# A change to a kernel

A Trainium2 kernel in raw Bass. Each change is traced through the code before it is run; then its result is given, and at the end why.

## The inputs

From the reference program:

~~~python
D_MODEL = 1024
BATCH = 1
SEQ = 1024
DEPTH = 1
CHUNK = 64
Q_BLOCK = 128
D_MIX = D_MODEL
GLA_WIDTH = D_MIX // 2
GLA_HEADS = 4
GLA_DV = GLA_WIDTH // GLA_HEADS
GLA_DK = GLA_DV // 2
GLA_LOWRANK = 16
GLA_TAU = 16.0
DIFF_WIDTH = D_MIX - GLA_WIDTH
DIFF_HEADS = 4
DIFF_DV = DIFF_WIDTH // DIFF_HEADS
DIFF_DQK = DIFF_DV // 2
ROPE_DIM = DIFF_DQK // 4
ROPE_THETA = 500000.0
MEM_LEN = 256
CROSS_HEADS = 4
CROSS_DH = D_MODEL // CROSS_HEADS
EPS = 1e-6
GLA_QK = GLA_HEADS * GLA_DK
DIFF_QK = DIFF_HEADS * 2 * DIFF_DQK
IN_SPLITS = (GLA_QK, GLA_QK, GLA_WIDTH, GLA_WIDTH, GLA_LOWRANK,
             DIFF_QK, DIFF_QK, DIFF_WIDTH, DIFF_WIDTH)
D_IN = 2 * GLA_QK + 2 * GLA_WIDTH + GLA_LOWRANK + 2 * DIFF_QK + 2 * DIFF_WIDTH
kernel_name = "hybrid_gla_diffattn_parallel_heads"
_drawn_inputs = setup_inputs
def setup_inputs(seed: int = 0) -> dict:
    key = jax.random.key(seed)
    ks = jax.random.split(key, 24)
    f32 = jnp.float32
    nrm = lambda k, shape, scale: jax.random.normal(k, shape, f32) * scale
    x = jax.random.normal(ks[0], (BATCH, SEQ, D_MODEL), f32)
    mem = jax.random.normal(ks[1], (BATCH, MEM_LEN, D_MODEL), f32)
    start = jax.random.randint(ks[2], (BATCH, 1), 0, 1024, dtype=jnp.int32)
    positions = (start + jnp.arange(SEQ, dtype=jnp.int32)[None, :]).astype(jnp.int32)
    return {
        "x": x,
        "mem": mem,
        "positions": positions,
        "norm_mix_w": 1.0 + nrm(ks[3], (DEPTH, D_MODEL), 0.02),
        "w_in": nrm(ks[4], (DEPTH, D_MODEL, D_IN), D_MODEL ** -0.5),
        "w_alpha2": nrm(ks[5], (DEPTH, GLA_LOWRANK, GLA_QK), GLA_LOWRANK ** -0.5),
        "b_alpha2": nrm(ks[6], (DEPTH, GLA_QK), 0.1),
        "gla_norm_w": 1.0 + nrm(ks[7], (DEPTH, GLA_DV), 0.02),
        "lam_q1": nrm(ks[8], (DEPTH, DIFF_DQK), 0.1),
        "lam_k1": nrm(ks[9], (DEPTH, DIFF_DQK), 0.1),
        "lam_q2": nrm(ks[10], (DEPTH, DIFF_DQK), 0.1),
        "lam_k2": nrm(ks[11], (DEPTH, DIFF_DQK), 0.1),
        "diff_norm_w": 1.0 + nrm(ks[12], (DEPTH, DIFF_DV), 0.02),
        "w_out": nrm(ks[13], (DEPTH, D_MIX, D_MODEL), D_MIX ** -0.5),
        "norm_cross_w": 1.0 + nrm(ks[14], (DEPTH, D_MODEL), 0.02),
        "norm_mem_w": 1.0 + nrm(ks[15], (DEPTH, D_MODEL), 0.02),
        "w_cq": nrm(ks[16], (DEPTH, D_MODEL, D_MODEL), D_MODEL ** -0.5),
        "w_ckv": nrm(ks[17], (DEPTH, D_MODEL, 2 * D_MODEL), D_MODEL ** -0.5),
        "w_co": nrm(ks[18], (DEPTH, D_MODEL, D_MODEL), D_MODEL ** -0.5),
        "final_norm_w": 1.0 + nrm(ks[19], (D_MODEL,), 0.02),
    }
def setup_inputs(seed=0):
    import zlib
    import numpy as np
    out = dict(_drawn_inputs(seed))
    spreads = {}
    factors = {'norm_mix_w': 3.011,
     'b_alpha2': 3.294,
     'gla_norm_w': 7.163,
     'lam_k1': 8.0,
     'lam_q2': 8.0,
     'diff_norm_w': 8.0,
     'norm_cross_w': 8.0,
     'norm_mem_w': 8.0,
     'final_norm_w': 2.838}
    for name, (base, spread) in spreads.items():
        noise = np.random.default_rng([zlib.crc32(name.encode()), seed]).standard_normal(out[name].shape)
        drawn = base * np.exp(spread * noise) if base else spread * noise
        out[name] = __import__('jax').numpy.asarray(drawn.astype(out[name].dtype))
    for name, factor in factors.items():
        out[name] = (out[name] * factor).astype(out[name].dtype)
    return out
~~~

## The kernel

This version passes the check below. Parts that the changes do not touch are left out, as marked.

~~~python
import math
from contextlib import ExitStack
import numpy as np
from concourse import mybir
F32 = mybir.dt.float32
F32R = mybir.dt.float32r
BF16 = mybir.dt.bfloat16
I32 = mybir.dt.int32
U32 = mybir.dt.uint32
ALU = mybir.AluOpType
ACT = mybir.ActivationFunctionType
AX = mybir.AxisListType
P = 128
S, D, M = 1024, 1024, 256
TT, KT, MT = S // P, D // P, M // P
EPS = 1e-6
CH = 64
GH, GDK, GDV, RANK = 4, 64, 128, 16
# ... lines 19 to 22 left out
NPAIR = GH // 2
GC = P
# ... lines 25 to 30 stand in the diff
NRAW = 4
NSTAGE = 4
# ... lines 33 to 36 left out
NK = [KT // 2 if kind in ("x", "y") else KT for kind, *_ in GROUPS]
W0 = [sum(NK[:g]) for g in range(len(NK) + 1)]
GROUP_AT = [g for g, n in enumerate(NK) for _ in range(n)]
# ... lines 40 to 49 left out
    slot, before, holder = [], [], {}
# ... lines 51 to 63 left out
OPENED = 3
# ... lines 65 to 82 left out
def stages():
# ... lines 84 to 89 left out
    plan = [("zeros",), *normed(0), *normed(1), ("sq", 2), *busy(0, 24), ("tr", 0, 0), ("pos",), ("scale", 2), ("tr", 0, 1)]
# ... lines 91 to 93 left out
    plan += [("G0", 0, 0), *normed(6), ("G0", 0, 1), ("z", 0), ("w", 4), *normed(7), ("gate", 0), *tr(4)]
# ... lines 95 to 97 left out
    plan += [("ga", 1), *normed(TT), ("w", 11), ("G0", 1, 0), ("z", 1), ("w", 12), ("ang",), ("gate", 1), ("G0", 1, 1)]
    plan += [*normed(TT + 1), ("G0", 1, 2), *tr(TT), ("w", 13), ("gsum", 1), ("G0", 1, 3), ("w", 14)]
    plan += [("G0", 1, 4), *tr(TT + 1), ("gexp", 1), ("w", 15), ("gdec", 1), ("G0", 1, 5), ("glaprep",), ("qk", 0)]
    plan += [("G0", 1, 6), ("kdT", 0), ("G0", 1, 7), ("sin",)] + [("G0e", 1, c) for c in range(4)]
# ... lines 102 to 107 stand in the diff
        if s + 1 < GLA_STEPS:
            plan.extend([("qk", s + 1), ("projb", s + 1)])
            plan.extend([("kdT", s + 1)] if new_states(s + 1) else [])
        passed = [("ofin", s - 1)] if s else []
# ... lines 112 to 114 left out
            plan.append(("o", s))
        else:
# ... lines 117 to 123 stand in the diff
        more = [("loadm", (n + 2) % TT, (n + 2) // TT)] if n + 2 < 2 * TT else []
        return [("MT", n % TT, n // TT), *more]
    last = DIFF_STEPS - 1
    n_turned = 0
    plan.extend([("S", 0), ("max", 0), ("E", 0), ("comb", 0)])
    plan.extend([("proja", GLA_STEPS + 2), ("TQK", 1), ("proj", GLA_STEPS + 2)])
    for i in range(last):
        plan.append(("S", i + 1))
        plan.append(("max", i + 1))
        plan.extend([("pvvar", i - 1)] if i else [])
        plan.extend(turned_maps(i))
        split = GLA_STEPS + i + 3 in PROJ_SPLIT
        if i + 2 < DIFF_STEPS and not split:
            plan.append(("TQK", i + 2))
        plan.extend([("pvfin", i - 1)] if i else [])
        plan.extend([("E", i + 1), ("comb", i + 1)])
        plan.extend([("loadm", 0, 0), ("loadm", 1, 0)] if i == DIFF_STEPS - TT - 4 else [])
        if split:
            plan.extend([("proja", GLA_STEPS + i + 3), ("TQK", i + 2)])
        if i + 3 < DIFF_STEPS:
            if i + 3 > DIFF_STEPS - TT and not split:
                plan.append(("proja", GLA_STEPS + i + 3))
                plan.extend(turned_tile(n_turned))
                n_turned += 1
            plan.append(("proj", GLA_STEPS + i + 3))
# ... lines 149 to 164 stand in the diff
        plan.extend(more)
        if n_turned < 2 * TT:
            plan.extend(turned_tile(n_turned))
            n_turned += 1
# ... lines 169 to 178 left out
    assert n_turned == 2 * TT
# ... lines 180 to 225 left out
    last = XH - 1
# ... lines 227 to 235 left out
    last = 2 * XH - 1
# ... lines 237 to 284 left out
        elif stage[0] in ("Q", "K"):
            n = place[(stage[0] + "e", *stage[1:])]
        return plan[n]
    after = {}
    for g in range(2, len(use)):
        before = use[g - 1]
# ... lines 291 to 331 left out
    for stage in plan:
# ... lines 333 to 339 left out
NTH = {}
# ... lines 341 to 343 left out
def at(kind, *which):
    return NTH[(kind, *which)]
def rings(kinds):
    out = {}
    for stage in PLAN:
        if stage[0] in kinds:
# ... lines 350 to 364 stand in the diff
PJ_BANKS = (0, 2, 3, 1)
# ... lines 366 to 368 left out
SPLIT = rings({"Ke", "V", "Qe"})
MIXED = rings({"O"})
SPLIT_Y = rings({"ya"})
SUMMED_Y = {stage: n for n, stage in enumerate(
    stage for stage in PLAN if stage[0] == "ysum" and stage[1] in ("s3", "s2"))}
def late_banks():
    bank = {stage: PJ_BANKS[n % 4] for stage, n in PJ.items()}
    for c, b in enumerate((0, 0, 0, 2, 3, 0, 2, 3)):
        bank[("K", c)] = b
# ... lines 378 to 384 left out
    before, held = {}, {}
    for stage in PLAN:
        if stage[0] in ("Ka", "Qa"):
            stage = (stage[0][0], *stage[1:])
        if stage in PJ and stage not in before:
# ... lines 390 to 395 left out
    for stage in PLAN:
        if stage[0] in kinds:
# ... lines 398 to 402 left out
    for stage in PJ:
# ... lines 404 to 409 left out
def wait(eng, sem, value):
    if value > 0:
        eng.wait_ge(sem, value)
def build(nc, a, out):
    with ExitStack() as ctx:
        def sb(name, shape, dt=F32, stack=ctx):
            return stack.enter_context(nc.sbuf_tensor(name, shape, dt))
        def sem(name):
            return ctx.enter_context(nc.semaphore(name))
# ... lines 419 to 423 left out
        rows = ExitStack()
        mixT = sb("mixT", [P, KT, S], F32, rows)
# ... lines 426 to 456 left out
        rs_o = sb("rs_o", [P, 2, 2])
# ... lines 458 to 470 left out
        part1 = ExitStack()
        memT_hi = sb("memT_hi", [P, KT, M], F32R, part1)
# ... lines 473 to 478 stand in the diff
        zone_z = ExitStack()
        q_dec = sb("q_dec", [P, NPAIR, S], F32, zone_z)
        k_inv = sb("k_inv", [P, NPAIR, S], F32, zone_z)
        k_end = sb("k_end", [P, NPAIR, S], F32, zone_z)
        zone_z.close()
        qkT_hi = sb("qkT_hi", [P, 2, S], F32R, part1)
        qkT_lo = sb("qkT_lo", [P, 2, S], F32R, part1)
        prob = sb("prob", [P, 2, S], F32, part1)
        zone_a = ExitStack()
        stage_in = sb("stage_in", [P, NSTAGE, D], F32, zone_a)
# ... lines 489 to 529 left out
        prT_lo = sb("prT_lo", [P, TT, P], F32R, part1)
        part1.close()
        rows = ExitStack()
# ... lines 533 to 537 left out
        cpT_hi = sb("cpT_hi", [P, MT, 512], F32R)
        cpT_lo = sb("cpT_lo", [P, MT, 512], F32R)
        tile_b = sb("tile_b", [P, D])
        x_res = sb("x_res", [P, TT, D])
        cv_hi = sb("cv_hi", [P, MT, D], F32R)
        cv_lo = sb("cv_lo", [P, MT, D], F32R)
        sb("above_prT", [P, 256])
        rows = ExitStack()
        late_sum = sb("late_sum", [P, KT // 2, 4 * P], F32, rows)
        late_part = sb("late_part", [P, TT // 2, WC], F32, rows)
        rows.close()
# ... lines 549 to 555 stand in the diff
        d_ga = sem("gate_weights_loaded")
        d_wa2 = sem("gate_second_weights_loaded")
        d_lam = sem("lambda_vectors_loaded")
        pos_dve, vec_pe, vec_dve = sem("position_rows"), sem("vectors_turned"), sem("vectors_ready")
        d_stage = [sem(f"input_tile_loaded{j}") for j in range(NSTAGE)]
        d_raw = [sem(f"weight_loaded{j}") for j in range(NRAW)]
        d_mixg = [sem(f"gla_mix_stored{j}") for j in range(2)]
        d_mixd = [sem(f"diff_mix_stored{j}") for j in range(4)]
        d_tile = [sem(f"mixed_tile_loaded{j}") for j in range(2)]
        d_xres = [sem(f"residual_loaded{j}") for j in range(TT)]
        d_fw = sem("final_weights_loaded")
        d_out = sem("out_stored")
        pool_c = sem("pool_consts")
# ... lines 569 to 588 left out
        o_pe, o_sum, o_act, o_dve, o_pool, of_dve = (sem(n) for n in (
            "gla_out_pe", "gla_out_summed", "gla_out_squares", "gla_out_var", "gla_out_rsqrt", "gla_out_done"))
        ring_pe, ring_act, ring_dve = sem("turned_pe"), sem("turned_hi"), sem("turned_lo")
        tq_pe, tq_act, tq_dve = sem("diff_qkT_pe"), sem("diff_qkT_hi"), sem("diff_qkT_lo")
        s_pe, s_max, s_act, s_dve = sem("scores_pe"), sem("scores_max"), sem("scores_exp"), sem("maps_combined")
        pv_pe, pv_sum, pv_act, pv_dve, pv_pool, pf_dve = (sem(n) for n in (
            "pv_pe", "pv_summed", "pv_squares", "pv_var", "pv_rsqrt", "pv_done"))
        pr_pe, pr_act, pr_dve = sem("late_proj_pe"), sem("late_proj_hi"), sem("late_proj_done")
# ... lines 597 to 604 left out
        yp_dve = sem("late_right_rows_added")
        xs_dve = sem("left_rows_added")
# ... lines 607 to 612 stand in the diff
        part_dve = sem("parts_added")
        n_act, n_dve, n_pool = sem("res_squares"), sem("res_var"), sem("res_rsqrt")
# ... lines 615 to 647 left out
        def cols(t, n=1):
            return slice(t * P, (t + n) * P)
# ... lines 650 to 653 left out
        def out_block(which, t, n=1):
            k, c = {"a11": (0, 4 + t), "a12": (4, 4 + t), "a21": (0, t), "a22": (4, t)}[which]
            return slice(k, k + 4), cols(c, n)
        def raw_block(which, t, n=1):
# ... lines 658 to 674 left out
        def late_block(which, t, n=1):
            rows, k = {"a11": (mixT, 0), "a12": (mixT, 4), "a21": (mixT_sum, 0), "a22": (mixT_sum, 4)}[which]
            return rows[:, k:k + 4, 4 * P + t * P:4 * P + (t + n) * P]
        def late_operand(p, t):
            src = (late_block("a11", t), late_block("a12", t), late_sum[:, :, cols(t)], late_block("a11", t),
                   late_block("a22", t), late_block("a21", t), late_block("a11", t))[p]
            rows = slice(4 * (p % 2), 4 * (p % 2) + 4)
            return src, actT_hi[:, rows, cols(t)], actT_lo[:, rows, cols(t)]
        def late_evicted(p, t):
            return y_dve, 4 * (p - 1) + t + 1
        def mixed_kept(half, h):
            return kept_act, MIXED[("O", half, h, 1)] + 1
# ... lines 687 to 694 left out
        def input_bank(t, kk):
            return banks[2 * (t % 2) + kk]
# ... lines 697 to 702 stand in the diff
            if kind == "T":
                i, g = w
                n = min(4, i % TT + 1 - 4 * g)
                ps = ps[:, 0:n * P].rearrange("p (j c) -> p j c", j=n)
                return prT_hi[:, 4 * g:4 * g + n, :], prT_lo[:, 4 * g:4 * g + n, :], ps
# ... lines 708 to 714 stand in the diff
            c = cols(i % TT)
            return qkT_hi[:, :, c], qkT_lo[:, :, c], banks[TQK_BANK[i]][:, 0:256].rearrange("p (j c) -> p j c", j=2)
        def late_job(stage):
            kind, *w = stage
            ps = banks[LATE_BANK[stage]]
            if kind == "K":
                return ck_hi[:, w[0], :], ck_lo[:, w[0], :], ps[:, 0:M], None
            if kind == "V":
                c = slice(WC * w[0], WC * w[0] + WC)
# ... lines 724 to 744 left out
        def _(sp):
            def load_input(t):
                src = a["x"][0, cols(t), :] if t < TT else a["mem"][0, cols(t - TT), :]
                sp.dma_start(stage_in[:, t % NSTAGE, :], src).then_inc(d_stage[t % NSTAGE], 16)
            def load_weight(n):
                if n < W0[-1]:
                    src, _ = weight_tile(n)
                    kind, *which = GROUPS[GROUP_AT[n]]
                    made, no = PRODUCT_WEIGHTS[kind][which[0]] if kind in ("x", "y") else ("", 0)
                    if made == "s":
                        sp.wait_ge(d_sum[kind][int(no)], 16 * len(OUT_SUMS[int(no)]))
# ... lines 756 to 758 left out
                    sp.dma_start(dst, src).then_inc(d_raw[n % NRAW], 16)
# ... lines 760 to 769 left out
            ):
                sp.dma_start(dst, src).then_inc(d_vec, 16)
# ... lines 772 to 774 left out
            sp.dma_start(ga_raw[:, :, :],
# ... lines 776 to 778 left out
            for r in range(0, 6 * RANK, RANK):
                sp.dma_start(wa2[r:r + RANK, :], a["w_alpha2"][0]).then_inc(d_wa2, 16)
            for stage in PLAN:
                kind, *w = stage
                if kind == "tr" and w[1] == 1 and w[0] + NSTAGE < TT + MT:
                    sp.wait_ge(tr_pe, at("tr", w[0], 1))
                    load_input(w[0] + NSTAGE)
                elif kind == "w":
                    if w[0] + NRAW < W0[-1]:
                        sp.wait_ge(w_dve, w[0] + 1)
                        load_weight(w[0] + NRAW)
# ... lines 790 to 810 stand in the diff
                elif kind == "fin":
                    sp.wait_ge(fo_dve, at("fin", w[0]))
                    sp.dma_start(out[0, cols(w[0]), :], x_res[:, w[0], :]).then_inc(d_out, 16)
                elif kind == "end":
                    t = w[0]
                    sp.wait_ge(fo_dve, TT - 3 + t)
                    sp.dma_start(out[0, cols(t), WC:D], x_res[:, t, WC:D]).then_inc(d_out, 16)
            sp.wait_ge(d_out, 16 * (TT + 2))
        @block.gpsimd
        def _(pool):
# ... lines 821 to 831 left out
            for stage in PLAN:
# ... lines 833 to 875 left out
                elif kind == "asum" and stage not in SUMMED:
# ... lines 877 to 882 left out
                    else:
                        pool.wait_ge(xa_dve, SPLIT_X[("xa", 3, t + 1)] + 1)
                        pool.wait_ge(ring_raw, RELOAD[("MT", 5 + t, 1)] + 1)
# ... lines 886 to 921 left out
        def _(act):
# ... lines 923 to 934 left out
            def copy(dst, src, scale=1.0):
                return act.activation(dst, src, ACT.Copy, scale=scale)
            for stage in PLAN:
# ... lines 938 to 946 left out
                elif kind == "tr":
                    hi, _ = input_dest(*w)
                    act.wait_ge(tr_pe, at(*stage))
                    ps = input_bank(*w).rearrange("p (j c) -> p j c", j=4)
                    copy(hi, ps).then_inc(tr_act, 1)
                elif kind == "w":
                    n = w[0]
                    act.wait_ge(d_raw[n % NRAW], 16 * (n // NRAW + 1))
                    wait(act, w_used, SLOT_BEFORE[n] + 1)
# ... lines 956 to 960 left out
                    _, scale = weight_tile(n)
# ... lines 962 to 984 left out
                elif kind == "qk":
# ... lines 986 to 994 left out
                    copy(k_hi[:, s % 2, :], k_inv[:, p, cols(t)]).then_inc(qk_act, 1)
                elif kind == "kdT":
# ... lines 997 to 1000 left out
                    copy(ke_hi[:, s % 2, :], kd_bank(s)[:, 0:P]).then_inc(kd_act, 1)
# ... lines 1002 to 1010 left out
                elif kind == "sc":
# ... lines 1012 to 1015 left out
                    copy(sc_hi[:, :, :], sc_f[:, :, :]).then_inc(sc_act, 1)
# ... lines 1017 to 1029 left out
                elif kind == "proj":
# ... lines 1031 to 1034 left out
                    wait(act, tq_pe, i - 1)
                    copy(qk_tok[:, i % 2, :, ROPE:DQK],
                         ps[:, 0:256].rearrange("p (j c) -> p j c", j=4)[:, :, ROPE:DQK])
                    wait(act, pv_pe, i - NV + TT)
                    copy(dv2[:, i % NV, 0, :], ps[:, 256:384])
                    act.wait_ge(pj_dve, s)
                    act.activation(tanh_g[:, 0:P], ps[:, 384:512], ACT.Tanh, scale=0.5).then_inc(pj_act, 1)
                elif kind == "TQK":
# ... lines 1043 to 1047 left out
                    wait(act, s_pe, i)
                    hi, _, ps = query_keys(i)
                    copy(hi, ps).then_inc(tq_act, 1)
                elif kind == "X" and w[0] == 0:
                    act.wait_ge(*matmuls_done(stage))
                    act.wait_ge(w_used, X_W0)
# ... lines 1054 to 1064 stand in the diff
                    if p in (0, 6):
                        act.wait_ge(ring_raw, RELOAD[("MT", 4 + t, p // 6)] + 1)
# ... lines 1067 to 1070 left out
                    src, hi, _ = operand(p, t)
                    copy(hi, src).then_inc(xa_act, 1)
                elif kind in ("T", "HT", "PT"):
                    act.wait_ge(ring_pe, TR[stage] + 1)
                    if stage == ("T", 0, 0):
                        act.wait_ge(of_dve, GLA_STEPS)
                    elif kind == "T":
                        act.wait_ge(pv_pe, w[0])
                    elif kind == "HT":
# ... lines 1080 to 1089 left out
                    hi, _, ps = ring_job(stage)
                    copy(hi, ps).then_inc(ring_act, 1)
                elif kind == "E":
# ... lines 1093 to 1095 left out
                    if i:
                        act.wait_ge(ring_pe, TR[("T", i - 1, (i - 1) % TT // 4)] + 1)
# ... lines 1098 to 1109 left out
                elif kind == "O":
                    half, h, d = w
# ... lines 1112 to 1115 left out
                    copy(rows[:, 2 * h + d, 4 * P:8 * P], banks[LATE_BANK[stage]],
                         -1.0 if half != h // 2 else 1.0).then_inc(kept_act, 1)
                elif kind == "ya":
# ... lines 1119 to 1132 left out
                    src, hi, _ = late_operand(p, t)
                    copy(hi, src).then_inc(ya_act, 1)
                elif kind == "yc":
                    act.wait_ge(*matmuls_done(("Y", 0, w[0])))
                    act.wait_ge(x_pe, at("SC", 1, XH - 1))
                    copy(late_part[:, w[0], :], banks[LATE_BANK[("Y", 0, w[0])]]).then_inc(y_copy, 1)
                elif kind in ("Ke", "V", "Qe"):
# ... lines 1140 to 1146 left out
                    hi, _, ps, scale = late_job(job)
                    copy(hi, ps, 1.0 if scale is None else scale).then_inc(pr_act, 1)
# ... lines 1149 to 1152 left out
                elif kind == "soft":
                    u = at("soft", *w)
                    act.wait_ge(x_max, u)
                    if u > 1:
                        act.wait_ge(ring_pe, TR[("PT", *divmod(u - 2, XH), 1)] + 1)
                    else:
                        act.wait_ge(w_dve, X_END)
                    for j in range(4):
                        t = 4 * w[0] + j
                        last = act.activation(
                            tile_a[:, M * j:M * j + M], wide[:, 2 + j // 2, M * (j % 2):M * (j % 2) + M],
# ... lines 1164 to 1171 left out
                    square(x_res[:, t, :], sq_x[:, TT + t:TT + t + 1], f_act, at("fsq", t))
                elif kind == "loadm":
# ... lines 1174 to 1188 stand in the diff
                elif kind == "endsq":
                    t = w[0]
                    act.wait_ge(*late_evicted(6, t))
                    square(x_res[:, t, WC:D], sq_o[:, t - 2, 1:2], e_act, t - 1)
                elif kind == "end":
# ... lines 1194 to 1197 left out
                    copy(left, left, rs_x[:, TT + t:TT + t + 1]).then_inc(fo_act, 1)
                    act.wait_ge(fo_act, t - 1)
                    act.dma_start(out[0, cols(t), 0:WC], left).then_inc(d_out, 16)
        @block.vector
        def _(dve):
# ... lines 1203 to 1211 left out
            for stage in PLAN:
# ... lines 1213 to 1281 left out
                elif kind == "w":
                    n = w[0]
                    dve.wait_ge(w_act, n + 1)
                    _, scale = weight_tile(n)
# ... lines 1286 to 1292 left out
                elif kind == "gsum":
# ... lines 1294 to 1301 left out
                    wait(dve, ge_dve, n)
# ... lines 1303 to 1341 left out
                elif kind == "qk":
# ... lines 1343 to 1346 left out
                    lo_part(k_lo[:, s % 2, :], k_inv[:, p, cols(t)], k_hi[:, s % 2, :]).then_inc(qk_dve, 1)
# ... lines 1348 to 1355 left out
                elif kind == "gmul":
                    s = w[0]
                    wait(dve, of_dve, s - 1)
# ... lines 1359 to 1371 left out
                elif kind == "kv":
# ... lines 1373 to 1375 left out
                    for n in new_states(s):
                        kv = banks[4 + s % 2][:, 0:256]
                        no = state_no(s, n)
                        wait(dve, st_dve, no - 1 if n > 1 else 0)
# ... lines 1380 to 1389 left out
                elif kind == "o":
# ... lines 1391 to 1393 left out
                    dve.tensor_reduce(o_f[:, s % 2, :, :], halves, AX.X, ALU.add).then_inc(o_sum, 1)
                elif kind == "ovar":
                    s = w[0]
                    dve.wait_ge(o_act, 2 * s + 2)
                    dve.tensor_scalar(var_o[:, s % 2, :], sq_o[:, s % 2, :], 1.0 / GDV, EPS,
                                      ALU.mult, ALU.add).then_inc(o_dve, 1)
                elif kind == "ofin":
# ... lines 1401 to 1413 stand in the diff
                    t = i % TT
# ... lines 1415 to 1419 left out
                    dve.wait_ge(of_dve, GLA_STEPS - (i < 2))
                    wait(dve, pf_dve, i - 3)
                    dve.scalar_tensor_tensor(gate[:, P * (i % 4):P * (i % 4) + P], tanh_g[:, 0:P], 1.0,
# ... lines 1423 to 1427 left out
                    wait(dve, tq_pe, i - 1)
# ... lines 1429 to 1432 left out
                elif kind == "TQK":
                    hi, lo, ps = query_keys(w[0])
                    dve.wait_ge(tq_act, w[0] + 1)
                    lo_part(lo, ps, hi).then_inc(tq_dve, 1)
# ... lines 1437 to 1440 left out
                elif kind == "asum" and stage in SUMMED:
# ... lines 1442 to 1444 left out
                    if which == "s3":
                        dve.wait_ge(ring_raw, RELOAD[("MT", 5 + t, 0)] + 1)
                        dve.wait_ge(xa_dve, SPLIT_X[("xa", 0, t + 1)] + 1)
                        ins = dve.tensor_tensor(a11, a11, a21, ALU.add)
                    elif which == "s2":
                        sum_ready(dve, ("asum", "s3", n))
                        dve.wait_ge(ring_raw, RELOAD[("MT", t + 1, 1)] + 1)
# ... lines 1452 to 1455 left out
                        ins = dve.tensor_tensor(a11, a11, a22, ALU.add)
# ... lines 1457 to 1463 stand in the diff
                    n = P * (i % TT + 1)
                    dve.wait_ge(s_pe, i + 1)
                    both = wide[:, :, :].rearrange("p (m j) c -> p m (j c)", m=2)[:, :, 0:n]
                    for m in [slice(0, 1), slice(1, 2)] if i == DIFF_STEPS - 1 else [slice(0, 2)]:
# ... lines 1468 to 1470 left out
                elif kind == "comb":
# ... lines 1472 to 1480 left out
                    for c in [slice(0, 512), slice(512, n)] if i == DIFF_STEPS - 1 else [slice(0, n)]:
                        dve.scalar_tensor_tensor(prob[:, 0, c], prob[:, 1, c], map_ratio[:, :],
                                                 prob[:, 0, c], ALU.mult, ALU.add).then_inc(s_dve, 1)
                elif kind == "PV":
# ... lines 1485 to 1487 left out
                    dve.tensor_reduce(pv_f[:, i % 2, :], halves, AX.X, ALU.add).then_inc(pv_sum, 1)
                elif kind == "pvvar":
# ... lines 1490 to 1493 left out
                                             ALU.mult, ALU.add).then_inc(pv_dve, 1)
# ... lines 1495 to 1504 stand in the diff
                elif kind in ("Ke", "V", "Qe"):
                    job = (kind[0], *w) if kind in ("Ke", "Qe") else stage
                    hi, lo, ps, scale = late_job(job)
# ... lines 1508 to 1585 left out
                elif kind == "Y" and w[0] > 0:
# ... lines 1587 to 1589 left out
                    first, second, third = late_part[:, t, :], late_second[:, t, :], late_third[:, t, :]
# ... lines 1591 to 1593 left out
                    elif p == 2:
                        dve.wait_ge(y_copy, t + 1)
                        dve.wait_ge(*mixed_kept(1, XH - 1))
                        dve.tensor_tensor(second, ps, first, ALU.subtract).then_inc(y_dve, 1)
# ... lines 1598 to 1603 left out
                    elif p == 5:
                        dve.wait_ge(yp_dve, 4)
                        dve.tensor_tensor(upper[:, WC:D], upper[:, WC:D], ps, ALU.subtract)
                        dve.tensor_tensor(lower[:, WC:D], lower[:, WC:D], ps, ALU.subtract).then_inc(y_dve, 1)
                    else:
                        dve.wait_ge(*late_evicted(5, t))
                        dve.tensor_tensor(upper[:, WC:D], upper[:, WC:D], ps, ALU.subtract).then_inc(y_dve, 1)
# ... lines 1611 to 1628 left out
                elif kind == "fvar":
                    c = slice(TT + w[0], TT + w[0] + 1)
                    dve.wait_ge(f_act, at("fsq", w[0]))
                    dve.tensor_scalar(var_x[:, c], sq_x[:, c], 1.0 / D, EPS, ALU.mult, ALU.add).then_inc(f_dve, 1)
# ... lines 1633 to 1639 left out
                elif kind == "half":
                    t = w[0]
                    dve.wait_ge(h_act, at("half", t))
# ... lines 1643 to 1661 left out
        def _(pe):
# ... lines 1663 to 1688 left out
            def late_bank(stage):
# ... lines 1690 to 1698 left out
                elif before is not None and before[0] == "Y":
                    pe.wait_ge(*late_evicted(*before[1:]))
# ... lines 1701 to 1720 stand in the diff
                for j, src in enumerate(parts):
                    last = pe.transpose(ps[:, cols(j)], src, ident[:, :])
                last.then_inc(ring_pe, 1)
            for stage in PLAN:
                kind, *w = stage
                if kind == "busy":
                    pe.wait_ge(pool_c, 4)
                    for _ in range(w[1]):
# ... lines 1729 to 1735 left out
                elif kind == "tr":
                    t, kk = w
                    pe.wait_ge(scaled, at("scale", t))
                    wait(pe, tr_dve, at(*stage) - 4)
# ... lines 1740 to 1745 left out
                elif kind == "ga":
# ... lines 1747 to 1749 left out
                    wait(pe, z_act, n)
# ... lines 1751 to 1773 left out
                elif kind == "G0":
                    n, k = w
                    half = ("G0h", k) in NTH and n == 0
# ... lines 1777 to 1781 left out
                    for c in range(4):
                        if k == 0:
                            wait(pe, g0_dve, 4 * n + c - 3)
# ... lines 1785 to 1790 left out
                elif kind == "kdT":
# ... lines 1792 to 1796 left out
                    wait(pe, kd_dve, keys_turned(s) - 1)
                    wait(pe, sc_cp, s)
                    pe.transpose(kd_bank(s)[:, 0:P], k_end[:, p, cols(t)], ident[:, :]).then_inc(kd_pe, 1)
                elif kind == "proj":
                    s = w[0]
                    if ("proja", s) not in NTH:
                        wait(pe, pj_dve, s)
                    if s == 0:
                        pe.wait_ge(tr_dve, at("tr", TT + 1, 1))
                    first = OPENED if s < GLA_STEPS else KT // 2
# ... lines 1807 to 1810 left out
                elif kind in ("proja", "projb") and w[0] < GLA_STEPS:
# ... lines 1812 to 1814 left out
                    if kind == "proja":
                        wait(pe, pj_dve, s - 1)
# ... lines 1817 to 1819 left out
                elif kind == "proja":
                    s = w[0]
                    wait(pe, pj_dve, s - 1 if s in PROJ_SPLIT else s)
# ... lines 1823 to 1826 left out
                elif kind == "sc":
                    s = w[0]
                    pe.wait_ge(qk_dve, s + 1)
                    wait(pe, sc_cp, s)
# ... lines 1831 to 1842 left out
                elif kind == "kv":
# ... lines 1844 to 1847 left out
                    wait(pe, st_dve, state_no(s, s % TT))
# ... lines 1849 to 1855 left out
                elif kind == "o":
# ... lines 1857 to 1861 left out
                    wait(pe, stl_dve, state_no(s, t))
                    wait(pe, o_sum, s)
# ... lines 1864 to 1880 left out
                elif kind == "TQK":
                    i = w[0]
                    pe.wait_ge(pj_dve, GLA_STEPS + i + 1)
                    wait(pe, tq_dve, i)
                    if TQK_BANK[i] == 1:
                        wait(pe, pv_sum, i - 2)
# ... lines 1887 to 1896 left out
                elif kind == "S":
# ... lines 1898 to 1900 left out
                    pe.wait_ge(tq_dve, i + 1)
                    wait(pe, s_act, i)
# ... lines 1903 to 1905 left out
                    for g in range(0, n, 512):
                        keys = slice(g, min(g + 512, n))
                        parts = ((qkT_hi, qkT_hi), (qkT_hi, qkT_lo), (qkT_lo, qkT_hi))
                        for m, (l, r) in enumerate(parts):
                            for half in range(2):
                                rows = slice(DQK * half, DQK * half + DQK)
                                last = pe.matmul(wide[:, 2 * half + g // 512, 0:keys.stop - g],
                                                 l[rows, 0, cols(t)], r[rows, 1, keys],
                                                 start=m == 0, stop=m == 2 and keys.stop < n)
                    for half in range(2):
                        c = (n - CH) % 512
                        last = pe.matmul(wide[:, 2 * half + (n - 1) // 512, c:c + CH], row_pick[:, :],
                                         row_neg[:, :], start=False, stop=True)
                    last.then_inc(s_pe, 1)
                elif kind == "T":
                    i, g = w
                    pe.wait_ge(s_dve, i + 1 + (g if i == DIFF_STEPS - 1 else 0))
                    if g:
                        pe.wait_ge(tq_dve, i + 2 if i + 1 < DIFF_STEPS else DIFF_STEPS)
                    turn(stage, [prob[:, 0, cols(b)] for b in range(4 * g, min(4 * g + 4, i % TT + 1))])
# ... lines 1926 to 1932 stand in the diff
                        v = (i - t + b) % NV
# ... lines 1934 to 1937 left out
                elif kind == "Ka":
                    job = ("K", *w)
                    pe.wait_ge(pj_dve, GLA_STEPS + DIFF_STEPS)
                    project(job, late_bank(job)[:, 0:M], weights(P * w[0]), memory_tokens(slice(0, M)), 0, 6)
                elif kind == "K":
                    open_already = ("Ka", *w) in NTH
                    ps = banks[LATE_BANK[stage]] if open_already else late_bank(stage)
                    if w[0] == 3:
                        pe.wait_ge(s_act, DIFF_STEPS)
                    last = project(stage, ps[:, 0:M], weights(P * (w[0] % 4)), memory_tokens(slice(0, M)),
                                   6 if open_already else 0)
                    signal(last, stage, pr_pe)
                elif kind == "V":
                    if LATE_BANK[stage] == 1:
                        pe.wait_ge(pv_sum, DIFF_STEPS)
# ... lines 1953 to 1962 stand in the diff
                    ps = late_bank(stage)
                    _, l_hi, l_lo = operand(p, t)
# ... lines 1965 to 1973 left out
                elif kind == "HT":
                    t, kk = w
                    pe.wait_ge(*row_ready(t))
                    turn(stage, [x_res[:, t, cols(4 * kk + j)] for j in range(4)])
                elif kind in ("Qa", "Q"):
# ... lines 1979 to 1985 stand in the diff
                    if kind == "Q":
                        signal(last, stage, pr_pe)
                elif kind == "SC":
                    half, h = w
                    pe.wait_ge(pr_dve, EVICTED[("Q", half, h, 1)])
                    wait(pe, x_act, at(*stage) - 1)
                    for t in range(4):
                        for d in range(2):
                            last = mm3(wide[:, 2 + t // 2, M * (t % 2):M * (t % 2) + M],
                                       cq_hi[:, d, cols(t)], cq_lo[:, d, cols(t)],
                                       ck_hi[:, 2 * h + d, :], ck_lo[:, 2 * h + d, :], d == 0, d == 1)
                    last.then_inc(x_pe, 1)
                elif kind == "PT":
                    half, h, m = w
                    pe.wait_ge(x_dve, at("soft", half, h))
# ... lines 2001 to 2007 stand in the diff
                        last = mm3(ps, cv_hi[:, m, c], cv_lo[:, m, c], cpT_hi[:, m, :], cpT_lo[:, m, :],
                                   m == 0, m == MT - 1)
                    last.then_inc(pr_pe, 1)
                elif kind == "Y":
# ... lines 2012 to 2016 left out
                    _, l_hi, l_lo = late_operand(p, t)
# ... lines 2018 to 2043 left out
~~~

## The check

Each version is built for the chip and then run in the instruction-level simulator with its race detector on. The run must end, and the outputs must be finite and agree with the reference within bounds. A version can fail by a data race, a semaphore race, a deadlock, NaN or inf, wrong values, a read of memory that it has not written, or a refusal by the build. The simulator fills memory that was never written with NaN and refuses most reads of bytes that still belong to an earlier tile. The race detector takes semaphore waits and drains, with what follows from them, as order. Queue order serves between TensorE's matmuls and transposes, except in the row-tile case below; on another engine it does not order a compute instruction's write after an earlier compute instruction's read, whatever the distance. It also counts as data races, when nothing orders them, two engines on one PSUM bank and 32-partition quadrant, reads included; two matmuls from different row tiles of one tiling mode into one bank and quadrant; and two Pool instructions in which different Q7 cores both read or both write the same 16 partitions, the cores being counted from each operand's start partition. A wait on an engine's compute instruction covers its earlier compute instructions. Most reads of SBUF or PSUM bytes last written under another tensor's name are refused, padding included.

## Change 1, to the kernel above

~~~diff
--- before.py
+++ after.py
@@ -25,6 +25,8 @@
 NCH = S // GC
 GLA_STEPS, DIFF_STEPS = NPAIR * TT, DH_N * TT
 NEG = -1e30
+BLK = 32
+STORED = 16 * P // BLK
 C_GQ, C_GK, C_GV, C_GG, C_GA, C_DQ = 0, 256, 512, 1024, 1536, 1552
 WC = 512
 NW = 13
@@ -102,6 +104,7 @@
     plan.extend([("rope",), ("proj", 0), ("gmul", 0), ("scp", 0), ("proja", 1)])
     for s in range(GLA_STEPS):
         plan.append(("sc", s))
+        plan.extend([("oturn", s - 2)] if s > 1 else [])
         plan.extend([("osq", s - 1)] if s else [])
         plan.extend([("kv", s)] if new_states(s) else [])
         plan.extend([("ovar", s - 1)] if s else [])
@@ -117,7 +120,7 @@
             plan.extend([*passed, ("proj", s + 1), ("o", s)])
     plan.extend([("osq", GLA_STEPS - 1), ("ovar", GLA_STEPS - 1)])
     plan.extend([("proja", GLA_STEPS + 1), ("TQK", 0), ("proj", GLA_STEPS + 1)])
-    plan.append(("ofin", GLA_STEPS - 1))
+    plan.extend([("oturn", GLA_STEPS - 2), ("ofin", GLA_STEPS - 1), ("oturn", GLA_STEPS - 1)])
     def turned_maps(i):
         return [("T", i, g) for g in range(i % TT // 4 + 1)]
     def turned_tile(n):
@@ -149,16 +152,17 @@
             if i + 3 > DIFF_STEPS - TT and split:
                 plan.extend(turned_tile(n_turned))
                 n_turned += 1
+        plan.extend([("pvturn", i - 1)] if i else [])
         if i == last - 2:
             plan.extend([("Ka", 0), ("PV", i), ("K", 0), ("Ke", 0)])
         elif i == last - 1:
             plan.extend([("K", 1), ("Ke", 1), ("PV", i)])
         else:
             plan.append(("PV", i))
-    plan.extend([*turned_maps(last), ("pvvar", last - 1), ("K", 2), ("pvfin", last - 1), ("Ke", 2)])
+    plan.extend([*turned_maps(last), ("pvvar", last - 1), ("K", 2), ("pvfin", last - 1), ("Ke", 2), ("pvturn", last - 1)])
     plan.extend(turned_tile(n_turned))
     n_turned += 1
-    plan.extend([("K", 3), ("Ke", 3), *turned_tile(n_turned), ("PV", last), ("pvvar", last), ("pvfin", last)])
+    plan.extend([("K", 3), ("Ke", 3), *turned_tile(n_turned), ("PV", last), ("pvvar", last), ("pvfin", last), ("pvturn", last)])
     n_turned += 1
     fill = [[("K", c), ("Ke", c)] for c in range(4, 8)] + [[("V", g, m)] for g in range(2) for m in range(MT)]
     for n, more in enumerate(fill):
@@ -350,15 +354,14 @@
             out[stage] = len(out)
     return out
 TQK_BANK = [1, 7] + [7 if i % TT < 4 else 1 for i in range(DIFF_STEPS - 2)]
-TR = rings({"T", "MT", "HT", "PT"})
-TURN_ACT = rings({"T", "HT", "PT"})
+TR = rings({"T", "HT", "PT"})
 SPLIT_X = rings({"xa"})
 SUMMED = {stage: n for n, stage in enumerate(
     stage for stage in PLAN if stage[0] == "asum" and stage[1] in ("s3", "s2", "s4"))}
 def ring_bank(stage):
     if stage[0] == "T":
         return 6 + stage[2]
-    return 7 if stage[0] == "MT" and not stage[2] else 6 + TR[stage] % 2
+    return 6 + TR[stage] % 2
 RELOADS = [stage for stage in PLAN if stage[0] == "MT"]
 RELOAD = {stage: n for n, stage in enumerate(RELOADS)}
 PJ = rings({"K", "V", "X", "Q", "O", "Y"})
@@ -473,6 +476,7 @@
         memT_lo = sb("memT_lo", [P, KT, M], F32R, part1)
         gate = sb("gate", [P, 512], F32, part1)
         mix_out = sb("mix_out", [P, 512], F32, part1)
+        mix_t = sb("mix_t", [P, 512], F32, part1)
         tanh_g = sb("tanh_g", [P, 256], F32, part1)
         o_f = sb("o_f", [P, 2, 2, P], F32, part1)
         pv_f = sb("pv_f", [P, 2, P], F32, part1)
@@ -549,7 +553,7 @@
         ck_hi = sb("ck_hi", [P, KT, M], F32R)
         ck_lo = sb("ck_lo", [P, KT, M], F32R)
         tile_a = sb("tile_a", [P, D])
-        mixed = nc.dram_tensor("mixed", (S, D), F32, kind="Internal").ap()
+        mixed = nc.dram_tensor("mixed", (D, S), F32, kind="Internal").ap()
         out_sums = {"x": nc.dram_tensor("out_sums", (4, KT // 2, P, WC), F32, kind="Internal").ap(),
                     "y": nc.dram_tensor("late_sums", (4, KT // 2, P, WC), F32, kind="Internal").ap()}
         d_vec = sem("vectors_loaded")
@@ -607,6 +611,7 @@
         xa_act, xa_dve = sem("out_operand_hi"), sem("out_operand_lo")
         pr_copy, xr_dve, xl_dve = sem("product_copied"), sem("lower_rows_added"), sem("upper_rows_added")
         ring_raw = sem("mixed_tiles_kept")
+        mg_dve, md_dve = sem("gla_mix_turned"), sem("diff_mix_turned")
         sum_dve = sem("weight_sums")
         d_first = [sem(f"lower_sum{j}") for j in range(2)]
         d_right = [sem(f"right_sum{j}") for j in range(2)]
@@ -697,6 +702,11 @@
         def input_dest(t, kk):
             hi, lo, c = (actT_hi, actT_lo, cols(t)) if t < TT else (memT_hi, memT_lo, cols(t - TT))
             return hi[:, 4 * kk:4 * kk + 4, c], lo[:, 4 * kk:4 * kk + 4, c]
+        def turned_rows(first, n, t, band):
+            tokens = slice(P * t + BLK * band, P * t + BLK * band + BLK)
+            return mixed[first:first + n, tokens].rearrange("(b r) c -> r b c", r=BLK)
+        def turned_blocks(first, n, band):
+            return mix_t[BLK * band:BLK * band + BLK, first:first + n].rearrange("r (b c) -> r b c", c=BLK)
         def ring_job(stage):
             kind, *w = stage
             ps = banks[ring_bank(stage)]
@@ -708,7 +718,7 @@
             if kind == "PT":
                 return cpT_hi[:, w[2], :], cpT_lo[:, w[2], :], ps
             t, kk = w
-            c = cols(t if kind == "MT" else t % 4)
+            c = cols(t % 4)
             return (actT_hi[:, 4 * kk:4 * kk + 4, c], actT_lo[:, 4 * kk:4 * kk + 4, c],
                     ps.rearrange("p (j c) -> p j c", j=4))
         def query_keys(i):
@@ -790,21 +800,23 @@
                     if w[0] == 7:
                         for j, name in enumerate(("lam_q1", "lam_k1", "lam_q2", "lam_k2")):
                             sp.dma_start(lam_in[:, j, :], a[name].partition_broadcast(P)[:, 0, :]).then_inc(d_lam, 16)
-                elif kind == "ofin":
+                elif kind == "oturn":
                     s = w[0]
                     p, t = divmod(s, TT)
-                    sp.wait_ge(of_dve, at("ofin", s))
-                    sp.dma_start(mixed[cols(t), 256 * p:256 * p + 256],
-                                 mix_out[:, 256 * (s % 2):256 * (s % 2) + 256]).then_inc(d_mixg[s % 2], 16)
-                elif kind == "pvfin":
+                    sp.wait_ge(mg_dve, s + 1)
+                    for a4 in range(P // BLK):
+                        sp.dma_start(turned_rows(256 * p, 256, t, a4),
+                                     turned_blocks(256 * (s % 2), 256, a4)).then_inc(d_mixg[s % 2], 16)
+                elif kind == "pvturn":
                     i = w[0]
                     h, t = divmod(i, TT)
-                    sp.wait_ge(pf_dve, at("pvfin", i))
-                    sp.dma_start(mixed[cols(t), GH * GDV + P * h:GH * GDV + P * h + P],
-                                 mix_out[:, P * (i % 4):P * (i % 4) + P]).then_inc(d_mixd[i % 4], 16)
+                    sp.wait_ge(md_dve, i + 1)
+                    for a4 in range(P // BLK):
+                        sp.dma_start(turned_rows(GH * GDV + P * h, P, t, a4),
+                                     turned_blocks(P * (i % 4), P, a4)).then_inc(d_mixd[i % 4], 16)
                 elif kind == "loadx":
                     if w[0] == 4:
-                        sp.wait_ge(pf_dve, DIFF_STEPS)
+                        sp.wait_ge(md_dve, DIFF_STEPS)
                     sp.dma_start(x_res[:, w[0], :], a["x"][0, cols(w[0]), :]).then_inc(d_xres[w[0]], 16)
                 elif kind == "loadw":
                     sp.dma_start(tile_b[:, :], a["final_norm_w"].partition_broadcast(P)).then_inc(d_fw, 16)
@@ -1054,11 +1066,12 @@
                     copy(partial(w[1]), banks[LATE_BANK[stage]]).then_inc(pr_copy, 1)
                 elif kind == "MT":
                     t, kk = w
-                    _, _, ps = ring_job(stage)
-                    act.wait_ge(ring_pe, TR[stage] + 1)
+                    n = RELOAD[stage]
+                    act.wait_ge(d_tile[n % 2], 16 * (n // 2 + 1))
                     act.wait_ge(dve_c, 4)
                     act.wait_ge(*matmuls_done(("proj", GLA_STEPS + DIFF_STEPS - TT + t)))
-                    copy(mixT[:, 4 * kk:4 * kk + 4, cols(t)], ps,
+                    loaded = tile_a[:, 512 * (n % 2):512 * (n % 2) + 512].rearrange("p (j c) -> p j c", j=4)
+                    copy(mixT[:, 4 * kk:4 * kk + 4, cols(t)], loaded,
                          (scale_neg if (t < TT // 2) != kk else scale_out)[:, kk:kk + 1]).then_inc(ring_raw, 1)
                 elif kind == "xa":
                     p, t = w
@@ -1174,15 +1187,16 @@
                     t, kk = w
                     n = RELOAD[("MT", t, kk)]
                     if n >= 2:
-                        act.wait_ge(ring_pe, TR[RELOADS[n - 2]] + 1)
+                        act.wait_ge(ring_raw, n - 1)
                     if kk == 0:
                         for j in range(2):
-                            act.wait_ge(d_mixg[j], 16 * GLA_STEPS // 2)
+                            act.wait_ge(d_mixg[j], STORED * GLA_STEPS // 2)
                     else:
                         i = DIFF_STEPS - TT + t
-                        act.wait_ge(d_mixd[i % 4], 16 * (i // 4 + 1))
-                    act.dma_start(tile_a[:, 512 * (n % 2):512 * (n % 2) + 512],
-                                 mixed[cols(t), 512 * kk:512 * kk + 512]).then_inc(d_tile[n % 2], 16)
+                        act.wait_ge(d_mixd[i % 4], STORED * (i // 4 + 1))
+                    rows = mixed[512 * kk:512 * kk + 512, cols(t)].rearrange("(j p) c -> p j c", p=P)
+                    act.dma_start(tile_a[:, 512 * (n % 2):512 * (n % 2) + 512].rearrange("p (j c) -> p j c", j=4),
+                                  rows).then_inc(d_tile[n % 2], 16)
                 elif kind == "half":
                     act.wait_ge(d_ypart[1], 16)
                     square(x_res[:, w[0], 0:WC], sq_o[:, w[0] - 2, 0:1], h_act, at("half", w[0]))
@@ -1401,13 +1415,27 @@
                     s = w[0]
                     j = s % 2
                     dve.wait_ge(o_pool, s + 1)
-                    if s >= 2:
-                        dve.wait_ge(d_mixg[j], 16 * (s // 2))
                     for hh in range(2):
                         c = slice(256 * j + P * hh, 256 * j + P * hh + P)
                         last = dve.scalar_tensor_tensor(mix_out[:, c], o_f[:, j, hh, :],
                                                         rs_o[:, j, hh:hh + 1], gate[:, c], ALU.mult, ALU.mult)
                     last.then_inc(of_dve, 1)
+                elif kind == "oturn":
+                    s = w[0]
+                    c = slice(256 * (s % 2), 256 * (s % 2) + 256)
+                    dve.wait_ge(of_dve, s + 1)
+                    if s >= 2:
+                        dve.wait_ge(d_mixg[s % 2], STORED * (s // 2))
+                    dve.transpose(mix_t[:, c], mix_out[:, c]).then_inc(mg_dve, 1)
+                elif kind == "pvturn":
+                    i = w[0]
+                    c = slice(P * (i % 4), P * (i % 4) + P)
+                    dve.wait_ge(pf_dve, i + 1)
+                    if i < 4:
+                        dve.wait_ge(d_mixg[i // 2], STORED * GLA_STEPS // 2)
+                    else:
+                        dve.wait_ge(d_mixd[i % 4], STORED * (i // 4))
+                    dve.transpose(mix_t[:, c], mix_out[:, c]).then_inc(md_dve, 1)
                 elif kind == "proj":
                     s = w[0]
                     i = s - GLA_STEPS
@@ -1457,7 +1485,7 @@
                     ins.then_inc(sum_dve, 1)
                 elif kind in ("T", "HT", "PT"):
                     hi, lo, ps = ring_job(stage)
-                    dve.wait_ge(ring_act, TURN_ACT[stage] + 1)
+                    dve.wait_ge(ring_act, TR[stage] + 1)
                     lo_part(lo, ps, hi).then_inc(ring_dve, 1)
                 elif kind == "max":
                     i = w[0]
@@ -1495,10 +1523,6 @@
                 elif kind == "pvfin":
                     i = w[0]
                     dve.wait_ge(pv_pool, i + 1)
-                    if i < 4:
-                        dve.wait_ge(d_mixg[i // 2], 16 * GLA_STEPS // 2)
-                    else:
-                        dve.wait_ge(d_mixd[i % 4], 16 * (i // 4))
                     c = slice(P * (i % 4), P * (i % 4) + P)
                     dve.scalar_tensor_tensor(mix_out[:, c], pv_f[:, i % 2, :], rs_o[:, i % 2, 0:1], gate[:, c],
                                              ALU.mult, ALU.mult).then_inc(pf_dve, 1)
@@ -1701,20 +1725,12 @@
                 elif before is not None:
                     pe.wait_ge(pr_dve, EVICTED[before])
                 return banks[LATE_BANK[stage]]
-            kept = [0]
             def turned_out(n):
-                mixed_tiles = sum(stage[0] == "MT" for stage in list(TR)[:n])
-                wait(pe, ring_dve, n - mixed_tiles)
-                if mixed_tiles > kept[0]:
-                    kept[0] = mixed_tiles
-                    pe.wait_ge(ring_raw, mixed_tiles)
+                wait(pe, ring_dve, n)
             def turn(stage, parts):
                 kind, *w = stage
                 if kind == "T":
                     turned_out(TR[("T", w[0], 0)])
-                elif kind == "MT":
-                    turned_out(TR[stage] - stage[2])
-                    pe.wait_ge(tq_dve, min(RELOAD[stage] + DIFF_STEPS - TT + 1, DIFF_STEPS))
                 else:
                     turned_out(TR[stage] - 1)
                 ps = banks[ring_bank(stage)]
@@ -1926,7 +1942,7 @@
                 elif kind == "PV":
                     i = w[0]
                     t = i % TT
-                    pe.wait_ge(ring_dve, TURN_ACT[("T", i, t // 4)] + 1)
+                    pe.wait_ge(ring_dve, TR[("T", i, t // 4)] + 1)
                     wait(pe, pv_sum, i)
                     pe.wait_ge(tq_dve, min(i + 3, DIFF_STEPS))
                     for b in range(t + 1):
@@ -1953,10 +1969,6 @@
                     last = project(stage, late_bank(stage), memory_tokens(cols(w[1])),
                                    lambda k, slot: (w_hi[:, slot, :], w_lo[:, slot, :]))
                     signal(last, stage, pr_pe)
-                elif kind == "MT":
-                    n = RELOAD[stage]
-                    pe.wait_ge(d_tile[n % 2], 16 * (n // 2 + 1))
-                    turn(stage, [tile_a[:, cols(4 * (n % 2) + j)] for j in range(4)])
                 elif kind == "X":
                     p, t = w
                     pe.wait_ge(xa_dve, SPLIT_X[("xa", p, t)] + 1)
@@ -1979,7 +1991,7 @@
                     half, h, d = w
                     job = ("Q", *w)
                     open_already = kind == "Q" and ("Qa", *w) in NTH
-                    pe.wait_ge(ring_dve, TURN_ACT[("HT", 4 * half + 3, 0 if kind == "Qa" and h + d == 0 else 1)] + 1)
+                    pe.wait_ge(ring_dve, TR[("HT", 4 * half + 3, 0 if kind == "Qa" and h + d == 0 else 1)] + 1)
                     ps = banks[LATE_BANK[job]] if open_already else late_bank(job)
                     last = project(job, ps, weights(P * (2 * (h % 2) + d)), activations(slice(0, 512)),
                                    KT // 2 if open_already else 0, KT // 2 if kind == "Qa" else KT)
@@ -2001,7 +2013,7 @@
                     turn(stage, [tile_a[:, M * t + P * m:M * t + P * m + P] for t in range(4)])
                 elif kind == "O":
                     half, h, d = w
-                    pe.wait_ge(ring_dve, TURN_ACT[("PT", half, h, 1)] + 1)
+                    pe.wait_ge(ring_dve, TR[("PT", half, h, 1)] + 1)
                     ps = late_bank(stage)
                     c = slice(XD * h + P * d, XD * h + P * d + P)
                     for m in range(MT):
~~~

### Trace

1. The diff, hunk by hunk.
- Constants: BLK = 32, STORED = 16·128/32 = 64.
- Plan: `oturn` and `pvturn` stages are added.
- `TR` loses "MT", `TURN_ACT` goes, and `ring_bank` becomes 6+g or parity.
- `mix_t` [P,512] F32 enters `part1` (2048 B per partition) before `tanh_g`.
- DRAM `mixed` becomes (D, S).
- Semaphores `mg_dve` and `md_dve` are added, with helpers `turned_rows` and `turned_blocks`.
- SP makes four stores of 32 partitions per step, and `loadx` waits on `md_dve`.
- ACT `MT` reads `tile_a` directly, and `loadm` has new waits and a new pattern.
- DVE `ofin` and `pvfin` lose their store waits, and two transposes are added.
- PE loses `MT` and `turned_out` is simplified. Indices move from `TURN_ACT` to `TR`.

2. Is the transpose algebra right? VectorE transposes each 32×32 block in place (the Trainium skill, VectorE page). So mix_t[32a+r, 32b+c] = mix_out[32a+c, 32b+r], that is token 32a+c, feature 32b+r. The store for band a writes mixed[first+32b+r, 128t+32a+c], as "(b r) c -> r b c" says. The reload "(j p) c -> p j c" puts feature 512kk+128j+p on partition p, block 4kk+j, which is the old layout of `mixT`. SBUF-side patterns keep partitions in dim 0. This closes.

3. Store counts. Each step adds 4·16 = 64. `oturn` s=2 waits d_mixg[0] ≥ 64, and s=15 waits d_mixg[1] ≥ 448. The total is 8·64 = 512 = STORED·16//2. `pvturn` i=4 waits d_mixd[0] ≥ 64, and i=31 waits d_mixd[3] ≥ 448. `loadm` for t=7, kk=1 waits 64·8 = 512. A step's stores on a semaphore start only after the previous step's 64 arrived, so no partial count passes. For i<4, columns 0..255 belong to d_mixg[0] and i//2 picks it. This closes.

4. Is `mix_out` overwritten while a transpose may still read it? DVE queue order is not enough. ofin(2) at step 3 overwrites what oturn(0) read at step 2. Before it, oturn(1) executes `dve.wait_ge(of_dve, s + 1)` = 2, which is ofin(1), queued behind oturn(0). That wait covers oturn(0). At the end, oturn(15) waits of_dve 16, which covers oturn(14). pvfin(2) comes after pvturn(0), whose pf_dve ≥ 1 is behind oturn(15). Later, pvfin(i) follows pvturn(i-1) waiting pf_dve ≥ i, behind pvturn(i-4). Every reuse is closed by these lines.

5. `mix_t` itself: the writer is the transpose, and SP waits mg_dve s+1 or md_dve i+1. Rewriting waits for the store count of step 3. This closes.

6. Reloads. loadm n waits ring_raw ≥ n-1, so MT n-2 has read its half of `tile_a`. ACT issues MT(n) and then loadm(n+2), so there is no self-block. MT waits d_tile[n%2] ≥ 16(n//2+1), issued two tiles earlier. loadm 8 at i=28 needs store 24 and pvturn(24) stands at i=25. loadm 15 needs store 31, and pvturn(31) precedes the fill stages. No cycle shows.

7. Turn ring. There are 4·(4+8) = 48 T entries, and T(31,1) is 47 on bank 7. HT 48 takes bank 6 after ring_dve ≥ 47, and HT 49 takes bank 7 after 48. T(i,0) waits for all earlier ones. Without MT, ring_act and ring_dve count alike, so `TR` serves for both. This closes.

8. Does the 2 KiB growth move anything that later tensors overlay? The printed late allocations after `part1.close()` are `cpT_hi` 4, `cpT_lo` 4, `tile_b` 4, `x_res` 32, `cv_hi` 8, `cv_lo` 8, then `sb("above_prT", [P, 256])` 1: 61 KiB. The `rows` scope closes and `ck_hi` starts right there. Lines 533 to 537 are left out, so this assumes that their scope is closed before `cpT_hi`.

9. The `part1` side: memT 16, gate 2, mix_out 2, tanh_g 1, o_f 2, pv_f 1, qkT and prob 24 make 48 KiB before and 50 now. Lines 489 to 529 are left out, and `prT_lo` is the last allocation. The otherwise unused 1 KiB pad is named for lifting what follows above `prT_lo`. It is needed only if the old end lay within that 1 KiB. The new end is then 1 to 2 KiB above the pad's end, while the pad and `ck_hi` did not move. Up to two KiB of `prT_lo` would lie under `ck_hi[:, 0]` and `ck_hi[:, 1]`.

10. What would that overlap do? At i = 30 the plan has T(30,0), T(30,1), then `("K", 1), ("Ke", 1), ("PV", i)`. ACT writes `ck_hi[:, 1, :]` once K 1 is done on PE, while PV(30) reads `prT_lo` tiles 0..6. PV(30) waits on ring_dve, pv_sum and tq_dve, none of which follows Ke(1). With the old end at the start of `ck_hi`, tile 6 sits inside `ck_hi[:, 1]`: an unordered write against a read. With a smaller old end, T(31,1) would instead overwrite `ck_hi` bytes that SC later reads under the other name.

11. Other overlays. The first-phase zone above is dead before `ck_hi` and `tile_a` are used. `x_res[:, 4]` still covers only qkT, and md_dve ≥ 32 implies the former pf_dve wait. `x_res[:, 0]` now covers `mix_t`, whose last reader is a store. The place of that load in the plan is left out.

12. Weighing. The data path, counts, buffer reuse and ring all close on printed lines. The one place that does not is the fixed pad under `ck_hi` against a `part1` that grew by 2 KiB. It rests on the pad's name and size, since the total is not printed. If the pad was tight, the first fault met is an unordered write to `ck_hi` against a PE read of `prT_lo` near i = 30. The forecast leans to a data race, with a pass close behind.

Verdict before the run: it fails with a data race (chance of passing: 45 in 100).

### Result

The version failed with a data race.

~~~text
RaceCondition: Single-core race (core 0)
WRITE(ck_hi) without proper synchronization with prior op WRITE(prT_lo) which is DVE instruction #990, but this WRITE is only synchronized with DVE instructions through #987.
Prior Instruction I-5138 : DVE TensorTensor wait:S[turned_hi]>=46 out=[dt.float32r@prT_lo_set+512:[[1024, 128], [1, 384]]] in=[dt.float32@banks6to7_set+512:[[1024, 128], [1, 384]], dt.float32@prT_hi_set+512:[[1024, 128], [1, 384]]] op=AluOpType.subtract  update:S[turned_lo]++1
Current Instruction I-2327 : ACT Activation wait:S[late_proj_pe]>=2 out=[dt.float32r@ck_hi_set+256:[[2048, 128], [1, 256]]] in=[dt.float32@bank0_set:[[512, 128], [1, 256]], 0, 1, 0] func=ActivationFunctionType.Copy  update:S[late_proj_hi]++1
~~~

## Trying a fix

Steps 9 and 10 found this fault: Ke 1's write of `ck_hi[:, 1, :]` (+256) meets DVE #990's `prT_lo` tiles 4 to 6 (+512, 384 columns), ordered only through #987. The late layout needs `mix_t`'s 2 KiB; padding before `x_res` also realigns it.

~~~diff
--- before.py
+++ after.py
@@ -543,4 +543,5 @@
         cpT_lo = sb("cpT_lo", [P, MT, 512], F32R)
         tile_b = sb("tile_b", [P, D])
+        sb("beside_mix_t", [P, 512])
         x_res = sb("x_res", [P, TT, D])
         cv_hi = sb("cv_hi", [P, MT, D], F32R)
~~~

The 512 fp32 columns lift `x_res`, `cv_hi`, `cv_lo` and `ck_hi` by the 2 KiB that `mix_t` added, so `ck_hi` again starts past `prT_lo`. `x_res[:, 2]` keeps its old neighbours. The SBUF total, and a later race over the stores, remain open. Chance of passing: 77 in 100.

The patched version was refused by the build.

~~~text
AssertionError: ran out of SBUF while allocating tensor tile_a (dt.float32[128, 1024]); need 4096B, have 2880B (base=226464, top=229344)
  line 2055, in kernel: build(nc, args, out)
  line 556, in build: tile_a = sb("tile_a", [P, D])
  line 419, in sb: return stack.enter_context(nc.sbuf_tensor(name, shape, dt))
~~~

### A second try, on top of the first

The run leaves the first cause untested; its patch fell short in space. `tile_a` starts at 226464 and finds 2880 of 4096 bytes. Without the 2048-byte pad it would have 4928, so the late layout can rise by only 832 bytes, and 2 KiB for `mix_t` cannot be matched there. The repair has to return `part1` to its old size. `mix_out` has become mere scratch between the product and its transpose. `ofin` and `pvfin` can write their products over `o_f` and `pv_f`, which they alone still read, and the transposes can go into `mix_out`, from which the stores then run. Each half of `o_f` or `pv_f` is refilled two steps later, so that reduction must wait for the transpose: `mg_dve` at s - 1, `md_dve` at i - 1.

~~~diff
--- before.py
+++ after.py
@@ -477,5 +477,4 @@
         gate = sb("gate", [P, 512], F32, part1)
         mix_out = sb("mix_out", [P, 512], F32, part1)
-        mix_t = sb("mix_t", [P, 512], F32, part1)
         tanh_g = sb("tanh_g", [P, 256], F32, part1)
         o_f = sb("o_f", [P, 2, 2, P], F32, part1)
@@ -543,5 +542,4 @@
         cpT_lo = sb("cpT_lo", [P, MT, 512], F32R)
         tile_b = sb("tile_b", [P, D])
-        sb("beside_mix_t", [P, 512])
         x_res = sb("x_res", [P, TT, D])
         cv_hi = sb("cv_hi", [P, MT, D], F32R)
@@ -708,5 +706,5 @@
             return mixed[first:first + n, tokens].rearrange("(b r) c -> r b c", r=BLK)
         def turned_blocks(first, n, band):
-            return mix_t[BLK * band:BLK * band + BLK, first:first + n].rearrange("r (b c) -> r b c", c=BLK)
+            return mix_out[BLK * band:BLK * band + BLK, first:first + n].rearrange("r (b c) -> r b c", c=BLK)
         def ring_job(stage):
             kind, *w = stage
@@ -1407,4 +1405,5 @@
                     dve.wait_ge(o_pe, at("o", s))
                     halves = last2[:, :, 0:2 * P].rearrange("p h (a c) -> p h c a", a=2)
+                    wait(dve, mg_dve, s - 1)
                     dve.tensor_reduce(o_f[:, s % 2, :, :], halves, AX.X, ALU.add).then_inc(o_sum, 1)
                 elif kind == "ovar":
@@ -1419,5 +1418,5 @@
                     for hh in range(2):
                         c = slice(256 * j + P * hh, 256 * j + P * hh + P)
-                        last = dve.scalar_tensor_tensor(mix_out[:, c], o_f[:, j, hh, :],
+                        last = dve.scalar_tensor_tensor(o_f[:, j, hh, :], o_f[:, j, hh, :],
                                                         rs_o[:, j, hh:hh + 1], gate[:, c], ALU.mult, ALU.mult)
                     last.then_inc(of_dve, 1)
@@ -1428,5 +1427,6 @@
                     if s >= 2:
                         dve.wait_ge(d_mixg[s % 2], STORED * (s // 2))
-                    dve.transpose(mix_t[:, c], mix_out[:, c]).then_inc(mg_dve, 1)
+                    products = o_f[:, s % 2, :, :].rearrange("p h c -> p (h c)")
+                    dve.transpose(mix_out[:, c], products).then_inc(mg_dve, 1)
                 elif kind == "pvturn":
                     i = w[0]
@@ -1437,5 +1437,5 @@
                     else:
                         dve.wait_ge(d_mixd[i % 4], STORED * (i // 4))
-                    dve.transpose(mix_t[:, c], mix_out[:, c]).then_inc(md_dve, 1)
+                    dve.transpose(mix_out[:, c], pv_f[:, i % 2, :]).then_inc(md_dve, 1)
                 elif kind == "proj":
                     s = w[0]
@@ -1515,4 +1515,5 @@
                     dve.wait_ge(pv_pe, i + 1)
                     halves = bank1[:, 0:2 * P].rearrange("p (a c) -> p c a", a=2)
+                    wait(dve, md_dve, i - 1)
                     dve.tensor_reduce(pv_f[:, i % 2, :], halves, AX.X, ALU.add).then_inc(pv_sum, 1)
                 elif kind == "pvvar":
@@ -1526,5 +1527,5 @@
                     dve.wait_ge(pv_pool, i + 1)
                     c = slice(P * (i % 4), P * (i % 4) + P)
-                    dve.scalar_tensor_tensor(mix_out[:, c], pv_f[:, i % 2, :], rs_o[:, i % 2, 0:1], gate[:, c],
+                    dve.scalar_tensor_tensor(pv_f[:, i % 2, :], pv_f[:, i % 2, :], rs_o[:, i % 2, 0:1], gate[:, c],
                                              ALU.mult, ALU.mult).then_inc(pf_dve, 1)
                 elif kind in ("Ke", "V", "Qe"):
~~~

With `mix_t` gone, `part1` and everything above it return to the layout that passed, so `ck_hi` clears `prT_lo` and `tile_a` fits. The plan puts `oturn` s - 2 before `o` s and `pvturn` i - 2 before `PV` i, so the new waits cannot block. The in-place products follow the squares through `o_pool` and, likely, `pv_pool`. A left-out reader, or a second race hidden in the reloads, is the remaining risk. Chance of passing: 84 in 100.

The patched version passed the check.

The pass confirms that returning `part1` to its old size removes the overlap; the patched version was not run on a chip. It cures the fault and gives up the separate `mix_t`. "The late layout needs `mix_t`'s 2 KiB" holds at most while `mix_t` stays in `part1`: the patch that passed drops it and leaves the late layout alone. "The repair has to return `part1` to its old size" is too strong: by the try's own count the late layout could rise by 832 bytes, so a growth of that size would also have fitted. "must wait" is false of the added `md_dve` wait: `pvturn` i - 1, queued before `PV` i, already waits for `pf_dve` i from `pvfin` i - 1, which is queued behind `pvturn` i - 2. Whether the `mg_dve` wait is redundant too rests on left-out lines. The try guessed that left-out lines read neither product, and that the left-out Pool stages wait for the variances, so that the in-place products follow the squares.

## Why change 1 failed

Tensors of different names may share bytes only where the later writer is ordered after every earlier access, and the checker takes semaphore waits and drains, with what follows from them, as that order. `mix_t` lifted `prT_lo` by 2 KiB into `ck_hi[:, 1]`, and the `Ke` 1 copy is not ordered after DVE's `("T", 30, 1)` write to `prT_lo`. In the kernel before the change, disjoint addresses protected the same `Ke` copy, not a wait.

A chip would be harmed (not run). The Trainium skill's architecture page calls unsynced access to the same memory a real hazard, and `PV` 30 still has to read those tiles after the `Ke` copy may land.

The trace in hindsight. The forecast was right. Steps 8 to 10 decided it.

Step 12 is false in "against a PE read of `prT_lo`": the checker first met DVE's write for `("T", 30, 1)`. Step 10 had the right `ck_hi` block, tile 6 and i = 30, but as the unordered partner it named only the `PV` 30 read. Its "instead" is false: with `prT_lo` ending more than 1536 bytes above the start of `ck_hi`, `("T", 31, 1)` also writes over bytes of `ck_hi[:, 0]` and `ck_hi[:, 1]` after their `Ke` copies, so a wait alone would not cure the overlap.

Steps 8 and 9 rested on left-out lines and on the pad's name. The result settles that the moved `prT_lo` reaches `ck_hi[:, 1]`. The counts in steps 3, 6 and 7 recompute correctly. The trace named no fault apart from this overlap, and the patched version, with `part1` back at its old size, passed.

To carry over. When a scope whose addresses are later reused grows, check whether its moved tensors, while still live, now reach bytes that the next phase writes, since nothing else may order the two.
